# A change to a kernel

A Trainium2 kernel in Tile. Each change is traced through the code before it is run; then its result is given, and at the end why.

## The inputs

From the reference program:

~~~python
D_MODEL = 2048
BATCH = 1
SEQ = 256
DEPTH = 2
CHUNK = 64
Q_BLOCK = 128
N_MIXERS = 2
CONV_WIDTH = 31
N_HEADS = 16
QK_NOPE_DIM = 128
QK_ROPE_DIM = 64
V_HEAD_DIM = 128
Q_LORA_RANK = 512
KV_LORA_RANK = 512
D_FF = 4 * D_MODEL
ROPE_THETA = 10000.0
NORM_EPS = 1e-6
LN_EPS = 1e-5
N_CONV_LAYERS = (DEPTH + 1) // 2
N_MLA_LAYERS = DEPTH // 2
kernel_name = "hybrid_conformer_conv_mla_sqrelu_trunk"
_drawn_inputs = setup_inputs
def setup_inputs(seed: int = 0) -> dict:
    key = jax.random.key(seed)
    ks = iter(jax.random.split(key, 32))
    f32 = jnp.float32
    def dense(shape, fan_in):
        return jax.random.normal(next(ks), shape, f32) * (fan_in ** -0.5)
    def gain(shape):
        return 1.0 + 0.02 * jax.random.normal(next(ks), shape, f32)
    def bias(shape):
        return 0.02 * jax.random.normal(next(ks), shape, f32)
    Nc, Nm, D = N_CONV_LAYERS, N_MLA_LAYERS, D_MODEL
    x = jax.random.normal(next(ks), (BATCH, SEQ, D), f32)
    positions = jnp.broadcast_to(jnp.arange(SEQ, dtype=jnp.int32)[None, :], (BATCH, SEQ))
    return {
        "x": x,
        "positions": positions,
        "norm_mixer_g": gain((DEPTH, D)),
        "norm_mlp_g": gain((DEPTH, D)),
        "conv_w_pw1": dense((Nc, D, 2 * D), D),
        "conv_b_pw1": bias((Nc, 2 * D)),
        "conv_w_dw": dense((Nc, CONV_WIDTH, D), CONV_WIDTH),
        "conv_b_dw": bias((Nc, D)),
        "conv_ln_g": gain((Nc, D)),
        "conv_ln_b": bias((Nc, D)),
        "conv_w_pw2": dense((Nc, D, D), D),
        "conv_b_pw2": bias((Nc, D)),
        "mla_w_in": dense((Nm, D, Q_LORA_RANK + KV_LORA_RANK + QK_ROPE_DIM), D),
        "mla_q_norm_g": gain((Nm, Q_LORA_RANK)),
        "mla_kv_norm_g": gain((Nm, KV_LORA_RANK)),
        "mla_w_q_up": dense((Nm, Q_LORA_RANK, N_HEADS * (QK_NOPE_DIM + QK_ROPE_DIM)), Q_LORA_RANK),
        "mla_w_kv_up": dense((Nm, KV_LORA_RANK, N_HEADS * (QK_NOPE_DIM + V_HEAD_DIM)), KV_LORA_RANK),
        "mla_w_o": dense((Nm, N_HEADS * V_HEAD_DIM, D), N_HEADS * V_HEAD_DIM),
        "mlp_w1": dense((DEPTH, D, D_FF), D),
        "mlp_w2": dense((DEPTH, D_FF, D), D_FF),
        "final_norm_g": gain((D,)),
    }
def setup_inputs(seed=0):
    import zlib
    import numpy as np
    out = dict(_drawn_inputs(seed))
    spreads = {}
    factors = {'norm_mixer_g': 4.019,
     'conv_b_pw1': 4.105,
     'conv_ln_g': 3.94,
     'conv_ln_b': 4.626,
     'conv_b_pw2': 2.671,
     'mla_q_norm_g': 8.0,
     'mla_kv_norm_g': 8.0,
     'final_norm_g': 2.905}
    for name, (base, spread) in spreads.items():
        noise = np.random.default_rng([zlib.crc32(name.encode()), seed]).standard_normal(out[name].shape)
        drawn = base * np.exp(spread * noise) if base else spread * noise
        out[name] = __import__('jax').numpy.asarray(drawn.astype(out[name].dtype))
    for name, factor in factors.items():
        out[name] = (out[name] * factor).astype(out[name].dtype)
    return out
~~~

## The kernel

This version passes the check below. Parts that the changes do not touch are left out, as marked.

~~~python
import math
from contextlib import ExitStack
from fractions import Fraction
import concourse.bass as bass
import concourse.tile as tile
from concourse import mybir
from concourse._compat import with_exitstack
from concourse.masks import make_identity
F32 = mybir.dt.float32
F32R = mybir.dt.float32r
BF16 = mybir.dt.bfloat16
I32 = mybir.dt.int32
# ... lines 13 to 15 left out
P = 128
D = 2048
KC = D // P
T = 2
S = T * P
FF = 4 * D
NB = 512
NNB = D // NB
W = 31
PAD = W - 1
H = 16
DN = 128
# ... lines 28 to 32 left out
PARTS = 4
PAD_CONST = 24
PAD_VECS = 16
PAD_SMALL = 8
PAD_RIGHT = 40
PAD_XT = 16
PAD_ASIDE = 16
PAD_KV = 48
PAD_STATS = 48
PAD_O = 16
WB = 6
LOOK = WB // 2 - 1
LAST_PE = 18
BUT_ONE_PE = 8
SIDE = 2
LAST_SIDE = (3, 6, 6)
JOIN = 14
LEAD = 7
# ... lines 51 to 60 stand in the diff
EPS = 1e-6
LN_EPS = 1e-5
SCALE = (DN + DR) ** -0.5
NEG = -1.0e30
TWO_PI = 2.0 * math.pi
def two_pi_parts(n, bits=6):
    rest = Fraction("6.283185307179586476925286766559005768394338798750")
    parts, lsb = [], Fraction(1, 8)
    for _ in range(n):
        q = (rest // lsb) * lsb
        parts.append(float(q))
        rest -= q
        lsb /= 1 << bits
    return parts
PI_PARTS = two_pi_parts(9)
@with_exitstack
def trunk_kernel(
# ... lines 78 to 97 left out
    mlp_w1: bass.AP,
    mlp_w2: bass.AP,
# ... lines 100 to 102 left out
):
# ... lines 104 to 107 left out
    wpool = ctx.enter_context(tc.tile_pool(name="wpool", bufs=2))
    small = ctx.enter_context(tc.tile_pool(name="small", bufs=1))
    psum, psum_cx = {}, [ExitStack()]
    def repool(name, **banks):
        psum_cx[0].close()
        psum_cx[0] = ExitStack()
        psum.clear()
        for kind, n in banks.items():
            psum[kind] = psum_cx[0].enter_context(tc.tile_pool(name=kind + name, bufs=n, space=PSUM, reuse_waits="tile"))
# ... lines 117 to 123 left out
    def nm(s):
        uid[0] += 1
        return f"{s}_{uid[0]}"
    def acc_tile():
        return psum["acc"].tile([P, NB], F32, tag="acc", name=nm("acc"))
    def tr_tile():
        return psum["tr"].tile([P, NB], F32, tag="tr", name=nm("tr")) if "tr" in psum else acc_tile()
    def load(srcs, nj, pool=None):
        shape = [P, nj, sum(src.shape[-1] for src in srcs)]
        if pool is None:
            raw = wpool.tile(shape, F32, tag="raw", name=nm("raw"), bufs=3)
        else:
            raw = pool.tile(shape, F32, tag="more", name=nm("raw"), bufs=1)
        at = 0
        for src in srcs:
            nc.sync.dma_start(raw[:, :, at : at + src.shape[-1]], src)
            at += src.shape[-1]
        return raw
    def split_half(raw, h, eng):
        _, nj, cols = raw.shape
# ... lines 144 to 146 left out
        nc.scalar.activation(hi, raw[:, js, :], AF.Copy)
        eng.tensor_tensor(lo, raw[:, js, :], hi.bitcast(F32), op=ALU.subtract)
        return hi, lo
    def split(raw, eng):
        half = raw.shape[1] // 2
        parts = [split_half(raw, h, eng) for h in range(2)]
# ... lines 153 to 158 left out
    def rows(w, k0, nk, c0, n):
        return w[k0 * P : (k0 + nk) * P, c0 : c0 + n].rearrange(
            "(j p) n -> p j n", p=P
        )
# ... lines 163 to 166 left out
    def hi_part(ps, hi, scale=1.0):
        nc.scalar.activation(hi, ps, AF.Copy, scale=scale)
    def lo_part(ps, hi, lo, scale=None):
        if scale is None:
# ... lines 171 to 175 left out
    def rsqrt(ms, n, eps, name):
# ... lines 177 to 179 left out
        nc.vector.tensor_scalar(v, ms, scalar1=eps, scalar2=None, op0=ALU.add)
# ... lines 181 to 184 left out
        nc.vector.scalar_tensor_tensor(out=y, in0=t, scalar=1.5, in1=y, op0=ALU.add, op1=ALU.mult)
# ... lines 186 to 189 left out
    def keep_warm(src, n):
        pt = acc_tile()
        for i in range(n):
            nc.tensor.transpose(pt[:, i % 4 * P : (i % 4 + 1) * P], src, ident)
    def rms_rstd(ssq, n_parts, dim, name):
        ms = small.tile([P, T], F32, tag=f"ms{name}", name=nm("ms"))
        if n_parts > 1:
            nc.vector.tensor_reduce(ms, ssq, axis=AX.X, op=ALU.add)
# ... lines 198 to 201 left out
    def to_T(src, k0, hi, lo, gain, pt=None):
        pt = pt if pt is not None else tr_tile()
        for j in range(2):
            for t in range(T):
                nc.tensor.transpose(
                    pt[:, j * S + t * P : j * S + (t + 1) * P],
                    src[:, t, (k0 + j) * P : (k0 + j + 1) * P],
# ... lines 209 to 216 left out
    xs = main.tile([P, T, D], F32, name="xs")
    for h in range(2):
        for t in range(T):
            (nc.sync, nc.scalar)[t].dma_start(
                xs[:, t, h * (D // 2) : (h + 1) * (D // 2)],
                x[0, t * P : (t + 1) * P, h * (D // 2) : (h + 1) * (D // 2)],
# ... lines 223 to 229 left out
        at = 0
# ... lines 231 to 238 left out
        at = 0
# ... lines 240 to 242 left out
    n_vecs, n_vecs2 = (sum(r for _, r in v) for v in (vec_rows, vec_rows2))
# ... lines 244 to 249 left out
    def right_pool(name, bufs):
        xt_cx[0].close()
        xt_cx[0] = ExitStack()
        return xt_cx[0].enter_context(tc.tile_pool(name=name, bufs=bufs, side="right", reuse_waits="tile"))
    ctx.callback(lambda: xt_cx[0].close())
    def open_xt(name, pad=0):
        pool = right_pool(name, 1)
        xt[:] = [
            pool.tile([P, KC // NNB, 2 * S], F32R, name=nm("xt")) for _ in range(NNB)
# ... lines 259 to 261 left out
    xh = lambda k: xt[k // 4][:, k % 4, :S]
# ... lines 263 to 265 left out
    xh_kt = lambda k, t: xh(k)[:, t * P : (t + 1) * P]
    xl_kt = lambda k, t: xl(k)[:, t * P : (t + 1) * P]
    def residual_stage(last, gain, r_scale=None):
        ssq = small.tile([P, T, NNB], F32, tag="ssq", name=nm("ssq"), bufs=2) if last else None
        def add(n, ps, t):
            sl = slice(n * NB, (n + 1) * NB)
            if r_scale is None:
                nc.vector.tensor_tensor(xs[:, t, sl], ps[t], xs[:, t, sl], op=ALU.add)
            else:
                nc.vector.scalar_tensor_tensor(
                    out=xs[:, t, sl], in0=ps[t], scalar=r_scale[:, t : t + 1], in1=xs[:, t, sl],
                    op0=ALU.mult, op1=ALU.add,
                )
        def prepare(n, only=None):
            sl = slice(n * NB, (n + 1) * NB)
            if last:
                if gain is not None:
                    for j in range(2):
                        to_T(xs, 4 * n + 2 * j, xh, xl, gain)
                for t in range(T) if only is None else [only]:
                    nc.scalar.activation(spare[-1](), xs[:, t, sl], AF.Square, accum_out=ssq[:, t, n : n + 1])
        return ssq, add, prepare
    def product_A(w, k_lo, nk, hi, lo, add, prepare, blocks=range(NNB), due=(), finish=None, before=None):
        due = list(due)
        for n in blocks:
            ps = [acc_tile() for _ in range(T)]
            n_end = 3 if finish is not None and n == blocks[-1] else 0
# ... lines 293 to 297 left out
            for u in range(nk // 4):
                wjs.append(load_split([rows(w, k_lo + 4 * u, 4, n * NB, NB)], 4))
# ... lines 300 to 304 left out
                while due:
                    prepare(due.pop(0))
                if u == 0 and n_end:
                    before()
            if n_end:
                for t in range(T):
                    for u in range(nk // 4 - n_end, nk // 4):
                        products(u, t)
                    add(n, ps, t)
                    prepare(n, t)
                    finish(t)
            else:
                for t in range(T):
                    add(n, ps, t)
                due.append(n)
        while due:
            prepare(due.pop(0))
    NPAIR = FF // P // PARTS // 2
    A11, A22, A12, S3, S1, S2, S4 = range(7)
    class Unit:
# ... lines 325 to 332 stand in the diff
        return [hi, lo]
    def split_into(parts, src):
        nc.scalar.activation(parts[0], src, AF.Copy)
        nc.vector.tensor_tensor(parts[1], src, parts[0].bitcast(F32), op=ALU.subtract)
    def stream(chunks, todo, blocked, pool):
        units = list(dict.fromkeys(unit for unit, _ in chunks))
        raws, parts, homes = {}, {}, {}
        def start(home):
            if len(raws) < len(units):
                unit = units[len(raws)]
                homes[unit] = home
                raws[unit] = load([unit.src], unit.nj, home)
        done = [0]
        def next_step():
            if todo and (todo[0] not in blocked or blocked[todo[0]]()):
                todo.pop(0)()
        def prep():
            n = done[0]
            if n == len(chunks):
                return
# ... lines 353 to 363 stand in the diff
            start(home)
        for n, (unit, c) in enumerate(chunks):
            chunk = unit.chunks[c]
            while done[0] < min(n + WB, len(chunks)):
                for _ in range(2 if len(todo) > 4 else 1):
                    next_step()
                prep()
            if done[0] == len(chunks):
                for fn in todo[: 2 if n < len(chunks) - 1 else None]:
                    todo.remove(fn)
                    fn()
            chunk.run(parts[unit])
            if chunk.now is not None:
                chunk.now()
            todo += chunk.after
        while todo:
            todo.pop(0)()
# ... lines 381 to 387 stand in the diff
            return first_tiles.pop("f", None) or mp.tile([P, 8, P], F32, tag="W", name=nm("W"), bufs=1)
        def up_units(hs, q, p, extra):
            sevens = SEVENS[layer][q]
# ... lines 391 to 396 stand in the diff
                        split_into(parts[h], raw[:, 8 * h : 8 * h + 8, :])
                    def run(parts):
                        if not ps:
# ... lines 400 to 411 stand in the diff
                    def out():
                        if b == 0:
                            held["u"] = u_tile()
                        nc.scalar.activation(held["u"][:, b, :], ps[0], AF.Relu)
# ... lines 416 to 422 stand in the diff
                n_s[0] += 1
                v = held["u"]
                if p in sevens:
                    held["f"] = f = f_tile()
                    nc.scalar.activation(f[:, 0:4, :].rearrange("p (b t) n -> p b (t n)", b=2), v, AF.Square)
                    held["src"], shape = f[:, 1:8, :], [P, 7, P]
                else:
                    nc.scalar.activation(v, v, AF.Square)
                    held["src"], shape = v, [P, 2, S]
                held["hl"] = [mp.tile(shape, F32R, tag="s" + c, name=nm("s" + c), bufs=N_S) for c in "hl"]
            def forms():
                if p in sevens:
                    f = held["f"]
                    nc.vector.tensor_tensor(
                        f[:, 4:6, :], f[:, 0:1, :].broadcast_to([P, 2, P]), f[:, 1:3, :], op=ALU.subtract
                    )
                    nc.vector.tensor_tensor(f[:, 6, :], f[:, 1, :], f[:, 5, :], op=ALU.subtract)
                    nc.vector.tensor_tensor(f[:, 7, :], f[:, 3, :], f[:, 6, :], op=ALU.subtract)
            def part():
                hs[p] = held["hl"]
                split_into(hs[p], held["src"])
            blocked[square] = lambda: n_s[0] < N_S and not (p in sevens and sums_left)
            return [up_unit(b) for b in range(2)]
        def down_units(hs, q, n2, held, final):
            sevens = SEVENS[layer][q]
            last_seven = max(sevens)
            last_plain = max((p for p in range(NPAIR) if p not in sevens), default=None)
            last = q == PARTS - 1
            if last and not made_stage:
                made_stage.append(residual_stage(True, next_gain, r2))
            nssq, _, prepare = made_stage[0] if last else (None, None, None)
            na, nb = 2 * n2, 2 * n2 + 1
            ends = (1, nb), (1, na), (0, nb), (0, na)
            banks, seen = held
            outs = {(1, nb): "P2", (1, na): "Q3", (0, nb): "P4", (0, na): "Q0"}
            tail = last and n2 == NNB // 2 - 1 and finish is not None
            kept, kept_uv = [], []
            def xs_add(n, src, t):
                sl = slice(n * NB, (n + 1) * NB)
                nc.vector.scalar_tensor_tensor(
                    out=xs[:, t, sl], in0=src, scalar=r2[:, t : t + 1], in1=xs[:, t, sl], op0=ALU.mult, op1=ALU.add
                )
            def mm(name, sh, sl, mh, ml, stop):
# ... lines 466 to 468 left out
                seen.add(name)
            def plain(p, k, part, n, t):
                gh, gl = (a[:, k, t * P : (t + 1) * P] for a in hs[p])
                bs = n - na
                mm(outs[t, n], gh, gl, part[0][:, bs, :], part[1][:, bs, :], (last or (t, n) == (0, na)) and p == last_plain and k == 1)
            def early():
# ... lines 475 to 478 left out
                def second():
                    xs_add(nb, banks["P1"], 1)
# ... lines 481 to 484 left out
                def fourth():
                    sums_left.clear()
                    xs_add(na, u, 1)
                    xs_add(na, v, 0)
                return [first, second, third, fourth]
            def end():
                if not last:
                    xs_add(na, banks.pop("Q0"), 0)
                    seen.remove("Q0")
                    return
                for t, n in ((0, nb), (1, nb), (1, na), (0, na)):
                    xs_add(n, banks[outs[t, n]], t)
                pre.extend((prepare, n) for n in (na, nb))
            def finale():
                before(nssq)
                for t in range(T):
                    for n in (nb, na):
                        for p, parts in kept:
                            for k in range(2):
                                plain(p, k, parts[k], n, t)
# ... lines 505 to 507 left out
            def next_prepare():
                if pre:
                    fn, n = pre.pop(0)
                    fn(n)
            def plain_unit(p):
                def chunk(k):
                    def prep(raw, parts):
                        parts[k] = hi_lo(2)
                        split_into(parts[k], raw[:, k, :].rearrange("p (b n) -> p b n", b=2))
                    def run(parts):
                        if tail and p >= NPAIR - 3:
                            if k == 0:
                                kept.append((p, parts))
                            if p == last_plain and k == 1:
                                finale()
                            return
                        for t, n in ends:
                            plain(p, k, parts[k], n, t)
                    after = []
                    if p == NPAIR - 2 and last and n2 == NNB // 2 - 1:
                        after = [next_prepare]
                    if k == 1 and p == last_plain and not tail:
# ... lines 530 to 537 stand in the diff
                    def fn(parts):
                        for name, f, key, i in names:
                            part = parts[key]
                            mm(name, *gh_gl(f), part[0][:, i, :], part[1][:, i, :],
                               closing and (not last or name in ("P1", "Q5", "Q6", "Q7")))
                    return fn
                def close_one():
                    sums_left.append(n2)
                    kept_uv.append(mp.tile([P, 2, NB], F32, tag="W", name=nm("W"), bufs=1))
                    nc.scalar.activation(kept_uv[0][:, 0, :], banks["P1"], AF.Copy)
                def close_two():
                    for t, n in ((1, nb), (1, na)):
                        xs_add(n, banks[outs[t, n]], t)
                def close_four():
                    while todo and last:
                        todo.pop(0)()
                    first, *others = early()
                    if not last:
                        xs_add(nb, banks["P4"], 0)
# ... lines 557 to 584 stand in the diff
                    ),
                    Chunk(t13, run([("Q5", S1, "t13", 0), ("Q7", S3, "t13", 1)])),
                    Chunk(
                        t24, run([("Q6", S2, "t24", 0), ("P4", A22, "t24", 1)]),
                        now=(close_four if closing else leave if not last and n2 == q % 2 else None),
                    ),
# ... lines 591 to 598 stand in the diff
        with ExitStack() as cx:
            mp = cx.enter_context(tc.tile_pool(name=f"mp{layer}", bufs=1, reuse_waits="tile"))
            todo, chunks = [], []
            mp.tile([P, PAD_ASIDE], F32, name="pad_aside")
            aside = mp.tile([P, S], F32R, name="aside")
            mp.tile([P, 64 - PAD_ASIDE], F32, name="pad_aside2")
            spare.append(lambda: mp.tile([P, 2, NB], F32, tag="W", name=nm("W"), bufs=1)[:, 0, :])
            def norm():
                r = rms_rstd(ssq, NNB, D, "n")
# ... lines 608 to 643 stand in the diff
        cv = cx.enter_context(tc.tile_pool(name="cv", bufs=1, reuse_waits="tile"))
        cv2 = cx.enter_context(tc.tile_pool(name="cv2", bufs=2, reuse_waits="tile"))
        squares_to = cv.tile([P, NB], F32, name="squares_to")
        spare.append(lambda: squares_to)
        vecs_cv = cv.tile([P, n_vecs - 4 * KC], F32, name="vecs_cv")
        vecs2_cv = cv.tile([P, 2 * KC], F32, name="vecs2_cv")
        b_pw1 = vecs_cv[:, 0 : 2 * KC]
        b_dw = vecs_cv[:, 2 * KC : 3 * KC]
        ln_g = vecs2_cv[:, 0:KC]
        ln_b = vecs2_cv[:, KC : 2 * KC]
        g_q = vecs2[:, 0 : QR // P]
        g_kv = vecs2[:, QR // P :]
        NW = W * KC // 4
        w_dw = cv.tile([P, W * KC], F32, name="w_dw")
        vecs_rows = stage_rows(cv, vec_rows, nc.scalar)
        xn = cv.tile([P, T, D], F32, tag="tok", name="xn")
        b2 = cv.tile([P, D], F32, name="b2")
        cn = cv.tile([P, T, D], F32, tag="tok", name="cn")
# ... lines 662 to 665 left out
        UC = 2
        NU = UC * KC
        raws, wjs = {}, {}
        def conv_load(n):
            if n < NU:
                c, k = n // UC, n % UC * 8
                raws[n] = load(
                    [rows(conv_w_pw1[0], k, 8, c * P, P), rows(conv_w_pw1[0], k, 8, D + c * P, P)], 8
                )
            elif n < NU + KC // 2:
                raws[n] = load([rows(conv_w_pw2[0], 2 * (n - NU), 2, 0, 2 * NB)], 2)
        def conv_half(n, h):
            if n < NU + KC // 2:
                wjs[n, h] = split_half(raws[n], h, nc.gpsimd if 0 < n + h and (n, h) < (NU + 1, 1) else nc.vector)
# ... lines 680 to 682 left out
        def conv_w(n, j):
            half = raws[n].shape[1] // 2
            hi, lo = wjs[n, j // half]
            return hi[:, j % half, :], lo[:, j % half, :]
        def conv_mm(c, k0, nk=4):
            for k in range(k0, k0 + nk):
                wh, wl = conv_w(UC * c + k // 8, k % 8)
                for b in range(2):
                    bs = slice(b * P, (b + 1) * P)
                    o = pss[c][b][:, :S]
                    nc.tensor.matmul(o, wh[:, bs], xh(k), start=k == 0, stop=False)
                    nc.tensor.matmul(o, wh[:, bs], xl(k), start=False, stop=False)
                    nc.tensor.matmul(o, wl[:, bs], xh(k), start=False, stop=k == KC - 1)
# ... lines 696 to 699 left out
        def sum_tile():
            return psum["sum"].tile([P, NB], F32, tag="sum", name=nm("sum"))
# ... lines 702 to 705 left out
        def glu(c):
# ... lines 707 to 709 left out
            va, ga = pss.pop(c)
            nc.scalar.activation(sg, ga[:, :S], AF.Sigmoid, bias=b_pw1[:, KC + c : KC + c + 1])
            if c == KC - 1:
                nc.vector.scalar_tensor_tensor(
                    out=ub[:, PAD:], in0=va[:, :S], scalar=b_pw1[:, c : c + 1], in1=sg, op0=ALU.add, op1=ALU.mult
# ... lines 715 to 719 left out
        def product(c, w):
            pr = cv2.tile([P, S], F32, tag="tp", name=nm("tp"), bufs=sum(LAST_SIDE))
            nc.scalar.activation(pr, ubs[c][:, w : w + S], AF.Copy, scale=tap(c, w))
            return pr
        def diag(c, w):
# ... lines 725 to 729 left out
            nc.scalar.activation(dg, ident, AF.Copy, scale=tap(c, w))
# ... lines 731 to 733 left out
        def last_products(w0, w1):
            for w in range(w0, w1):
# ... lines 736 to 738 left out
        def but_one_products():
            but_one_sum.append(acc_tile()[:, :S])
# ... lines 741 to 745 left out
        def start_sum(c):
# ... lines 747 to 753 left out
            else:
                pcs[c] = acc_tile()[:, :S]
                o = sum_tile()[:, :S]
                last_sum.append(o)
# ... lines 758 to 763 left out
        def side_sum(c):
            ps = sides[c]
            step = 1
            while step < len(ps):
                for i in range(0, len(ps) - step, 2 * step):
                    nc.gpsimd.tensor_tensor(ps[i], ps[i], ps[i + step], op=ALU.add)
                step *= 2
        def dve_tap(c):
            w = left[c].pop(0)
            out = pcs[c]
            if w is None:
                nc.vector.tensor_tensor(out, out, sides[c][0], op=ALU.add)
                return
            if c == KC - 1 and w == LAST_PE + n_side(c):
                nc.vector.tensor_scalar(
                    out, ubs[c][:, w : w + S], scalar1=tap(c, w), scalar2=b_dw[:, c : c + 1],
                    op0=ALU.mult, op1=ALU.add,
                )
                return
            if not left[c]:
                if c >= KC - 2:
                    half = cv2.tile([P, S], F32, tag="half", name=nm("half"), bufs=1)
                    nc.vector.scalar_tensor_tensor(
                        out=half, in0=ubs[c][:, w : w + S], scalar=tap(c, w), in1=out, op0=ALU.mult, op1=ALU.add
                    )
                    nc.vector.tensor_tensor(ca_part(c), (last_sum if c == KC - 1 else but_one_sum)[0], half, op=ALU.add)
                    return
                out = ca_part(c)
            nc.vector.scalar_tensor_tensor(
                out=out, in0=ubs[c][:, w : w + S], scalar=tap(c, w), in1=pcs[c], op0=ALU.mult, op1=ALU.add
            )
        def dve_taps(c, fill):
            n, last = 0, turns.get("last")
            lead = 0 if c in (0, KC - 1) else LEAD
            while sum(len(v) for v in left.values()) > rest(c):
# ... lines 799 to 801 left out
                if ready[-1] == KC - 1 and len(left[KC - 1]) == 1 and len(ready) > 1:
                    ready.pop()
                k = next((k for k in ready[:2] if k != last), None)
                if fill and (k is None or n >= FILL_AT[c == KC - 1]):
                    fill.pop(0)()
                if k is None:
                    k = ready[0]
                if c == KC - 1 and k == c and len(left[c]) == 1:
                    while fill:
                        fill.pop(0)()
# ... lines 812 to 818 left out
                last = turns["last"] = k
                n += 1
            while fill:
                fill.pop(0)()
# ... lines 823 to 831 left out
        def ln_stats(c):
            fill = []
            if c % 2 == 1:
                ct = cts[c // 2]
                for t in range(T):
                    fill.append(
                        lambda t=t: nc.vector.bn_stats(stats[:, t, c // 2, :], ct[:, t * S : (t + 1) * S])
                    )
                fill.append(lambda: nc.scalar.activation(
                    cn[:, :, (c - 1) * P : (c + 1) * P], ct.rearrange("p (t n) -> p t n", t=T), AF.Copy
                ))
            return fill
# ... lines 844 to 846 left out
        for i in range(4):
            w_rows.append(cv.tile([P, P], F32, tag="stage", name=nm("stage"), bufs=6))
# ... lines 849 to 853 left out
        with tc.manual_schedule():
            warm(AF.Sqrt)
            xst = cv.tile([P, NNB, 6], F32, name="xst")
# ... lines 857 to 859 left out
            for h in range(2):
                hs = slice(h * D // 2, (h + 1) * D // 2)
                nc.scalar.activation(xn[:, 1, hs], xs[:, 1, hs], AF.Square, accum_out=xsq[:, h : h + 1])
            for n in range(NNB):
                nc.vector.bn_stats(xst[:, n, :], xs[:, 0, n * NB : (n + 1) * NB])
            turn((vecs, vecs_cv), vecs_rows)
            keep_warm(xs[:, 1, D - P :], N_WARM)
            nc.vector.bn_aggr(xmv, xst.rearrange("p a b -> p (a b)"))
            nc.vector.tensor_tensor(ms0[:, 0:1], xmv[:, 0:1], xmv[:, 0:1], op=ALU.mult)
            nc.vector.tensor_tensor(ms0[:, 0:1], ms0[:, 0:1], xmv[:, 1:2], op=ALU.add)
            nc.vector.tensor_scalar(
                ms0[:, 1:2], xsq[:, 0:1], scalar1=xsq[:, 1:2], scalar2=1.0 / D, op0=ALU.add, op1=ALU.mult
            )
            r0 = rsqrt(ms0, T, EPS, "n")
            def norm0(n):
                for t in range(T):
                    nc.vector.tensor_scalar(
                        xn[:, t, n * NB : (n + 1) * NB], xs[:, t, n * NB : (n + 1) * NB],
                        scalar1=r0[:, t : t + 1], scalar2=None, op0=ALU.mult,
                    )
            def turn0(n):
                for j in range(2):
                    pt = acc_tile() if n == 2 else sum_tile() if n == 1 or j == 1 else None
                    to_T(xn, 4 * n + 2 * j, xh, xl, g_mix[0], pt)
            for n in range(NNB):
# ... lines 885 to 890 left out
            pss[0] = [acc_tile() for _ in range(2)]
# ... lines 892 to 906 left out
            for c in range(1, KC + 1):
# ... lines 908 to 912 left out
                fill = ln_stats(c - 4 if c < KC else KC - 3) if c > 3 else []
                fill, copies = fill[:T], fill[T:]
# ... lines 915 to 992 left out
            for m in range(NP):
# ... lines 994 to 997 left out
                for j in range(2):
# ... lines 999 to 1001 left out
                    wh, wl = conv_w(NU + m, j)
# ... lines 1003 to 1014 left out
        ssq, add, prepare = residual_stage(True, g_mlp[0])
# ... lines 1016 to 1020 left out
    with tc.tile_pool(name="rt", bufs=1, reuse_waits="tile") as rt:
# ... lines 1022 to 1030 left out
        MAGIC = 1.5 * 2.0**23
# ... lines 1032 to 1035 left out
        def turns(dst, src, unit):
            nc.vector.tensor_scalar(
                dst, src, scalar1=1.0 / (TWO_PI * unit), scalar2=MAGIC, op0=ALU.mult, op1=ALU.add
# ... lines 1039 to 1071 left out
    with ExitStack() as cx:
        at = cx.enter_context(tc.tile_pool(name="at", bufs=1, reuse_waits="tile"))
# ... lines 1074 to 1087 left out
        HG = 4
# ... lines 1089 to 1093 left out
        units, pieces = [], {}
        def unit(key, srcs, shape):
# ... lines 1096 to 1104 left out
        def q_units(g):
            hs = slice(g * HG, (g + 1) * HG)
# ... lines 1107 to 1121 left out
        raws, parts = {}, {}
        def u_load(n):
            if n < len(units):
                srcs, shape = units[n]
                raw = raws[n] = wpool.tile(shape, F32, tag="raw", name=nm("raw"), bufs=3)
# ... lines 1127 to 1150 left out
        at.tile([P, PAD_KV], F32, name="pad_kv")
# ... lines 1152 to 1192 left out
        def kv_piece(g, i, c):
# ... lines 1194 to 1200 left out
            if c < 2:
                o = po[:, :S]
                ns = slice(c * (DN + DV), c * (DN + DV) + DN)
                for j in range(NJ):
                    wh, wl = w_at(key, j)
# ... lines 1206 to 1209 left out
            else:
# ... lines 1211 to 1213 left out
                for j in range(NJ):
                    wh, wl = (a.rearrange("p (h n) -> p h n", h=2)[:, :, DN:] for a in w_at(key, j))
                    mm3(o, kvh[:, j, ts], kvl[:, j, ts], wh, wl, j == 0, j == NJ - 1)
                nc.vector.tensor_copy(vvs[g][:, t, 2 * i * DV : 2 * (i + 1) * DV], po[:, : 2 * DV])
        def qn_piece(g, i):
# ... lines 1219 to 1225 left out
            for j in range(NJ):
                wh, wl = w_at(key, j)
# ... lines 1228 to 1231 left out
        def qp_piece(g, t):
# ... lines 1233 to 1236 left out
            for j in range(NJ):
                wh, wl = w_at(key, j)
# ... lines 1239 to 1257 left out
        def qp_turn(g, m):
# ... lines 1259 to 1268 left out
            hs = slice(2 * m, 2 * m + 2)
            o = pt.rearrange("p (i n) -> p i n", i=2)
            nc.scalar.activation(qpAs[g][:, hs, :], o, AF.Copy)
            nc.scalar.activation(qpB[g % 2][:DR, hs, :], o[:DR], AF.Copy)
# ... lines 1273 to 1304 left out
        def weights(h):
            pr, zs = prs[h], zss.pop(h)
# ... lines 1307 to 1310 left out
        def weights_turn(h):
            pr = prs.pop(h)
# ... lines 1313 to 1316 left out
            nc.scalar.activation(pT, pt[:, : 3 * P], AF.Copy)
        def values(h):
            g, i = divmod(h, HG)
            pT = pTs.pop(h)
# ... lines 1321 to 1329 left out
        def o_piece(k):
            m, j = divmod(k, 2)
            if k == 0:
                ps_o.extend([[acc_tile() for _ in range(T)] for _ in range(2)])
            start_unit(("o", m), j)
            wh, wl = w_at(("o", m), j)
            for b in range(2):
                bs = slice(b * NB, (b + 1) * NB)
                for t in range(T):
                    mm3(ps_o[b][t], oh_kt(k, t), ol_kt(k, t), wh[:, bs], wl[:, bs], k == 0, k == H - 1)
        with tc.manual_schedule():
# ... lines 1341 to 1347 left out
            ps = [[acc_tile() for _ in range(2)] for _ in range(T)]
            for k in range(KC):
# ... lines 1350 to 1352 left out
                if k in (4, 8):
                    due.pop(0)()
                if k == KC - 4:
                    r = rms_rstd(ssq, NNB, D, "n")
                wh, wl = w_at(("kv", u), j)
                for t in range(T):
                    for i in range(2):
                        ns = slice(i * NKV, (i + 1) * NKV)
                        mm3(ps[t][i][:, :NKV], xh_kt(k, t), xl_kt(k, t), wh[:, ns], wl[:, ns], k == 0, k == KC - 1)
            for t in range(T):
                for i in range(2):
                    nc.scalar.activation(
                        ckv[:, t, i * NKV : (i + 1) * NKV], ps[t][i][:, :NKV], AF.Copy, scale=r[:, t : t + 1]
                    )
            ps = [acc_tile() for _ in range(T)]
            for k in range(KC):
# ... lines 1369 to 1372 left out
                wh, wl = w_at(("q", u), j)
                for t in range(T):
                    mm3(ps[t], xh_kt(k, t), xl_kt(k, t), wh, wl, k == 0, k == KC - 1)
                if k == 0:
                    sq = squares(ckv, KR)
                if k == 3:
                    normed(ckv, KR, sq)
                    kps = []
                    for t in range(T):
# ... lines 1382 to 1387 left out
                        kps.append(hhl.rearrange("p a b -> p (a b)").bitcast(F32))
# ... lines 1389 to 1392 left out
                if k == 13:
# ... lines 1394 to 1397 left out
                    nc.scalar.activation(kpA, pt[:, :S], AF.Copy)
                    nc.scalar.activation(kpB[:DR, :], pt[:DR, S:], AF.Copy)
            cq = at.tile([P, T, QR], F32, tag="cx", name="cq")
            for t in range(T):
                nc.scalar.activation(cq[:, t, :], ps[t], AF.Copy, scale=r[:, t : t + 1])
            sq = squares(cq, QR)
            gp.append(right_pool("gp", 2))
# ... lines 1405 to 1428 left out
            for g in range(NG):
                for i in range(HG):
                    h = g * HG + i
                    n = -(-len(work) // (HG - i))
                    todo, work = work[:n], work[n:]
                    scores(h)
                    piece(todo.pop(0))
                    prefetch(1)
                    piece(todo.pop(0))
# ... lines 1438 to 1445 left out
                    for w in todo:
# ... lines 1447 to 1461 left out
        ssq, add, prepare = residual_stage(True, g_mlp[1])
        for b in range(2):
            for t in range(T):
                add(b, ps_o[b], t)
        product_A(mla_w_o[0], 0, H, oh_kt, ol_kt, add, prepare, range(2, NNB), range(2))
    fin = {}
    def load_gain():
        fp = right_pool("fin", 1)
        fin["g"] = gf = fp.tile([P, D], F32, name="gf")
        nc.scalar.dma_start(gf, final_norm_g.rearrange("(a n) -> a n", a=1).partition_broadcast(P))
    def gained(t, n):
        sl = slice(n * NB, (n + 1) * NB)
        nc.vector.tensor_tensor(xs[:, t, sl], xs[:, t, sl], fin["g"][:, sl], op=ALU.mult)
    def finish(ssq, t):
# ... lines 1476 to 1479 left out
        n = NNB - 1
        nc.vector.scalar_tensor_tensor(
            out=part[t], in0=ssq[:, t, n : n + 1], scalar=1.0 / D, in1=part[t], op0=ALU.mult, op1=ALU.add
        )
        n = NNB - 2
        nc.vector.tensor_scalar(v, ssq[:, t, n : n + 1], scalar1=1.0 / D, scalar2=part[t], op0=ALU.mult, op1=ALU.add)
# ... lines 1486 to 1488 left out
        nc.vector.tensor_scalar(q, q, scalar1=-0.5, scalar2=1.5, op0=ALU.mult, op1=ALU.add)
        nc.vector.tensor_tensor(y, y, q, op=ALU.mult)
        for n in range(NNB):
            ob = xs[:, t, n * NB : (n + 1) * NB]
            if n >= NNB // 2:
                nc.vector.scalar_tensor_tensor(
                    out=ob, in0=ob, scalar=y, in1=fin["g"][:, n * NB : (n + 1) * NB], op0=ALU.mult, op1=ALU.mult
                )
            else:
                nc.scalar.activation(ob, ob, AF.Copy, scale=y)
            nc.sync.dma_start(out[0, t * P : (t + 1) * P, n * NB : (n + 1) * NB], ob)
    part = []
    def before(ssq):
        for t in range(T):
            m = small.tile([P, 1], F32, tag="msp", name=nm("msp"), bufs=2)
            nc.vector.tensor_reduce(m, ssq[:, t, : NNB // 2], axis=AX.X, op=ALU.add)
            nc.vector.tensor_scalar(m, m, scalar1=1.0 / D, scalar2=EPS, op0=ALU.mult, op1=ALU.add)
            part.append(m)
            for n in range(NNB // 2):
                gained(t, n)
    mlp(1, ssq, None, finish, before, load_gain)
_INS = [
    "x", "positions", "norm_mixer_g", "norm_mlp_g", "conv_w_pw1", "conv_b_pw1", "conv_w_dw", "conv_b_dw",
    "conv_ln_g", "conv_ln_b", "conv_w_pw2", "conv_b_pw2", "mla_w_in", "mla_q_norm_g", "mla_kv_norm_g",
    "mla_w_q_up", "mla_w_kv_up", "mla_w_o", "mlp_w1", "mlp_w2", "final_norm_g",
]
def kernel(**inputs):
    import numpy as np
    import concourse.bacc as bacc
    from concourse.bass_utils import run_bass_kernel_spmd
# ... lines 1519 to 1524 stand in the diff
        args.append(nc.dram_tensor(f"in_{name}", a.shape, mybir.dt.from_np(a.dtype), kind="ExternalInput").ap())
    args.append(nc.dram_tensor("out_0", (1, S, D), F32, kind="ExternalOutput").ap())
    with tile.TileContext(nc) as tc:
        trunk_kernel(tc, *args)
    r = run_bass_kernel_spmd(nc, [arrays], core_ids=[0])
    return r.results[0]["out_0"]
~~~

## The check

Each version is built for the chip and then run in the instruction-level simulator with its race detector on. The run must end, and the outputs must be finite and agree with the reference within bounds. A version can fail by a data race, a semaphore race, a deadlock, NaN or inf, wrong values, a read of memory that it has not written, or a refusal by the build. The simulator fills memory that was never written with NaN and refuses most reads of bytes that still belong to an earlier tile. Tile gives a tile its slot at its first write; tiles of one tag take their slots in the order in which the code first writes them, while other ready work may be reordered; a deadlock over slots is found when the kernel is built.

## Change 1, to the kernel above

~~~diff
--- before.py
+++ after.py
@@ -51,10 +51,9 @@
 REST = (16, 18, 22)
 LAST_REST = (20, 16, 0)
 FILL_AT = (5, 15)
-ORDERS = "ST" * 8, "TS" * 8
-N_S, N_U = 10, 4
-SEVENS = tuple((tuple(range(8)),) * 3 + (last,) for last in ((0, 2, 4), (0, 2)))
-MADE = tuple((range(8),) * 3 + (last,) for last in ((0, 2, 1, 3, 4, 5, 6, 7),) * 2)
+AHEAD = 10
+N_S, N_U = 9, 3
+SEVENS = tuple((tuple(range(8)),) * 3 + (last,) for last in ((0, 1, 2, 4), (0, 2, 4)))
 N_WARM = 14
 N_WARM_LN = (4, 20, 6)
 TOKENS_AT = 3
@@ -325,8 +324,8 @@
         def __init__(self, src, nj, chunks):
             self.src, self.nj, self.chunks = src, nj, chunks
     class Chunk:
-        def __init__(self, prep, run, after=(), now=None, ahead=None):
-            self.prep, self.run, self.after, self.now, self.ahead = prep, run, after, now, ahead
+        def __init__(self, prep, run, after=(), now=None):
+            self.prep, self.run, self.after, self.now = prep, run, after, now
     def hi_lo(n):
         hi = wpool.tile([P, n, NB], F32R, tag="hi", name=nm("hi"), bufs=WB)
         lo = wpool.tile([P, n, NB], F32R, tag="lo", name=nm("lo"), bufs=WB)
@@ -353,11 +352,6 @@
             done[0] += 1
             unit, c = chunks[n]
             unit.chunks[c].prep(raws[unit], parts.setdefault(unit, {}))
-            if done[0] < len(chunks):
-                unit, c = chunks[done[0]]
-                if unit.chunks[c].ahead is not None:
-                    unit.chunks[c].ahead(raws[unit])
-                unit, c = chunks[n]
             if c == unit.last_read:
                 start(homes[unit])
         for home in (None, None, None, pool):
@@ -381,7 +375,7 @@
     def mlp(layer, ssq, next_gain, finish=None, before=None, last_w1=None):
         w1, w2 = mlp_w1[layer], mlp_w2[layer]
         r2 = small.tile([P, T], F32, tag="r2", name=nm("r2"), bufs=2)
-        made_stage, pre, first_tiles, blocked, n_s, sums_left = [], [], {}, {}, [0], []
+        made_stage, pre, first_tiles, blocked, n_s, sums_left, fills = [], [], {}, {}, [0], [], []
         def u_tile():
             return first_tiles.pop("u", None) or mp.tile([P, 2, S], F32, tag="U", name=nm("U"), bufs=N_U)
         def f_tile():
@@ -391,6 +385,7 @@
             held = {}
             def up_unit(b):
                 ps = []
+                follows = (q * NPAIR + p) * 2 + b > AHEAD
                 def chunk(h):
                     def prep(raw, parts):
                         parts[h] = [a.rearrange("p a (j n) -> p (a j) n", n=P) for a in hi_lo(2)]
@@ -400,12 +395,12 @@
                             ps.append(acc_tile()[:, :S])
                         wh, wl = parts.pop(h)
                         o = ps[0]
-                        xh_k = lambda k: xh(k) if k or (q, p, b) == (0, MADE[layer][0][0], 0) else aside
+                        xh_k = lambda k: aside if k == 0 and follows else xh(k)
                         for low in (h, 1 - h):
                             for j in range(8):
                                 k = 8 * h + j
                                 if low:
-                                    nc.tensor.matmul(o, wl[:, j, :], xh_k(k), start=False, stop=False)
+                                    nc.tensor.matmul(o, wl[:, j, :], xh(k), start=False, stop=False)
                                 else:
                                     nc.tensor.matmul(o, wh[:, j, :], xh_k(k), start=k == 0, stop=False)
                                     nc.tensor.matmul(o, wh[:, j, :], xl(k), start=False, stop=k == KC - 1)
@@ -416,7 +411,8 @@
                     if h == 0:
                         return Chunk(prep, run)
                     return Chunk(prep, run, [square, forms, part] + extra if b == 1 else [], now=out)
-                unit = Unit(rows(w1, 0, KC, ((q * NPAIR + p) * 2 + b) * P, P), KC, [chunk(h) for h in range(2)])
+                src = w1[(q * NPAIR + p) * 2 + b].rearrange("p (k n) -> p k n", n=P)
+                unit = Unit(src, KC, [chunk(h) for h in range(2)])
                 unit.last_read = 1
                 return unit
             def square():
@@ -530,8 +526,8 @@
                         return Chunk(prep, run, now=end)
                     return Chunk(prep, run, after)
                 return [chunk(k) for k in range(2)], 1
-            def seven_unit(p):
-                x, tt = [], []
+            def seven_unit(p, src):
+                tt = []
                 gh_gl = lambda f: (a[:, f, :] for a in hs[p])
                 closing = final and p == last_seven
                 def run(names):
@@ -557,28 +553,30 @@
                     todo[:0] = [first, *others]
                 def leave():
                     n_s[0] -= 1
-                def sums(raw):
-                    x.append(raw.rearrange("p j (b n) -> p (j b) n", b=2))
-                    tt.extend(mp.tile([P, 2, NB], F32, tag=c, name=nm(c), bufs=1) for c in ("T", "V"))
-                    nc.vector.tensor_tensor(
-                        tt[0], x[0][:, 0:1, :].broadcast_to([P, 2, NB]), x[0][:, 1:3, :], op=ALU.add
-                    )
+                def fill():
+                    tt.append(mp.tile([P, 2, NB], F32, tag="T", name=nm("T"), bufs=2))
+                    nc.gpsimd.dma_start(tt[0], src[:, 0:1, :].broadcast_to([P, 2, NB]))
+                    nc.gpsimd.dma_start(tt[0], src[:, 1:3, :], accum_op=ALU.add)
+                fills.append(fill)
                 def one(raw, parts):
                     parts["one"] = hi_lo(1)
-                    split_into(parts["one"], x[0][:, 1:2, :])
-                    nc.vector.tensor_tensor(tt[1][:, 0, :], tt[0][:, 0, :], x[0][:, 2, :], op=ALU.add)
+                    tt.append(mp.tile([P, 2, NB], F32, tag="V", name=nm("V"), bufs=1))
+                    split_into(parts["one"], raw[:, 0:1, :])
+                    nc.vector.tensor_tensor(tt[1][:, 0, :], tt[0][:, 0, :], raw[:, 1, :], op=ALU.add)
                 def two(raw, parts):
                     parts["two"] = hi_lo(2)
-                    split_into(parts["two"], x[0][:, 2:4, :])
-                    nc.vector.tensor_tensor(tt[1][:, 1, :], tt[1][:, 0, :], x[0][:, 3, :], op=ALU.add)
+                    split_into(parts["two"], raw[:, 1:3, :])
+                    nc.vector.tensor_tensor(tt[1][:, 1, :], tt[1][:, 0, :], raw[:, 2, :], op=ALU.add)
                 def t13(raw, parts):
                     parts["t13"] = hi_lo(2)
                     split_into(parts["t13"], tt[0])
+                    if fills:
+                        fills.pop(0)()
                 def t24(raw, parts):
                     parts["t24"] = hi_lo(2)
                     split_into(parts["t24"], tt[1])
                 return [
-                    Chunk(one, run([("P1", A11, "one", 0)]), now=close_one if closing else None, ahead=sums),
+                    Chunk(one, run([("P1", A11, "one", 0)]), now=close_one if closing else None),
                     Chunk(
                         two, run([("Q3", S4, "two", 0), ("P2", A12, "two", 1)]),
                         now=close_two if closing and not last else None,
@@ -591,8 +589,13 @@
                 ], 1
             made = []
             for p in range(NPAIR):
-                chunks, last_read = seven_unit(p) if p in sevens else plain_unit(p)
-                unit = Unit(rows(w2, 2 * (q * NPAIR + p), 2, na * NB, 2 * NB), 2, chunks)
+                src = w2[q * NPAIR + p, n2]
+                if p in sevens:
+                    chunks, last_read = seven_unit(p, src.rearrange("p (i n) -> p i n", n=NB))
+                    unit = Unit(src[:, NB:].rearrange("p (i n) -> p i n", n=NB), 3, chunks)
+                else:
+                    chunks, last_read = plain_unit(p)
+                    unit = Unit(src.rearrange("p (j n) -> p j n", j=2), 2, chunks)
                 unit.last_read = last_read
                 made.append(unit)
             return made
@@ -608,36 +611,35 @@
                 nc.vector.tensor_tensor(r2, r, r, op=ALU.mult)
             def put(unit, cs=None):
                 chunks.extend((unit, c) for c in (range(len(unit.chunks)) if cs is None else cs))
-            def ups(hs, q):
-                end = norm if q == 0 else last_w1 if q == PARTS - 1 else None
-                return [
-                    unit for p in MADE[layer][q]
-                    for unit in up_units(hs, q, p, [end] if p == MADE[layer][q][-1] and end is not None else [])
-                ]
-            hs, run = {}, ({}, set())
-            for unit in ups(hs, 0):
-                put(unit)
+            extras = {
+                (0, 1): [lambda: second_copy()],
+                (0, AHEAD // 2 - 1): [norm],
+                (PARTS - 1, NPAIR - 1): [last_w1] if last_w1 is not None else [],
+            }
+            def second_copy():
+                nc.scalar.activation(aside, xh(0).bitcast(F32), AF.Copy)
+            hs = [{} for _ in range(PARTS)]
+            tiles = [
+                unit for q in range(PARTS) for p in range(NPAIR)
+                for unit in up_units(hs[q], q, p, extras.get((q, p), []))
+            ]
+            pairs, run = [], ({}, set())
             for q in range(PARTS):
-                now, hs = hs, {}
-                more = ups(hs, q + 1) if q < PARTS - 1 else []
                 for n2 in ((0, 1) if q % 2 else (1, 0)):
                     final = q == PARTS - 1 or n2 == 1 - q % 2
-                    units = down_units(now, q, n2, run, final)
-                    sevens = [p for p in SEVENS[layer][q]]
-                    plain = [p for p in range(NPAIR) if p not in sevens]
-                    if more:
-                        for c in ORDERS[not final]:
-                            put(more.pop(0) if c == "T" else units[(sevens if c == "S" else plain).pop(0)])
-                        if not final:
-                            assert not more and not sevens and not plain
-                    else:
-                        for unit in units:
-                            put(unit)
+                    pairs += down_units(hs[q], q, n2, run, final)
                     if final:
                         run = ({}, set())
+            for _ in range(AHEAD):
+                put(tiles.pop(0))
+            while pairs:
+                if tiles:
+                    put(tiles.pop(0))
+                put(pairs.pop(0))
             with tc.manual_schedule():
-                nc.scalar.activation(aside, xh(0).bitcast(F32), AF.Copy)
                 first_tiles.update(u=u_tile(), f=f_tile())
+                for _ in range(2):
+                    fills.pop(0)()
                 stream(chunks, todo, blocked, mp)
             return made_stage[0][0], [lambda fn=fn, n=n: fn(n) for fn, n in pre]
     with ExitStack() as cx:
@@ -1519,6 +1521,11 @@
     nc = bacc.Bacc("TRN2", target_bir_lowering=False, num_devices=1, dynamic_dma_scratch_size=1024)
     arrays, args = {}, []
     given = {name: np.ascontiguousarray(inputs[name]) for name in _INS}
+    w1, w2 = given["mlp_w1"], given["mlp_w2"]
+    w1 = w1.reshape(2, KC, P, FF // P, P).transpose(0, 3, 2, 1, 4)
+    w2 = w2.reshape(2, FF // P // 2, 2, P, NNB // 2, 2, NB).transpose(0, 1, 4, 3, 2, 5, 6)
+    given["mlp_w1"] = np.ascontiguousarray(w1).reshape(2, FF // P, P, D)
+    given["mlp_w2"] = np.ascontiguousarray(w2).reshape(2, FF // P // 2, NNB // 2, P, 4 * NB)
     given["inv_freq"] = (10000.0 ** (-np.arange(0, DR, 2, dtype=np.float64) / DR)).astype(np.float32)[None, :]
     for name, a in given.items():
         arrays[f"in_{name}"] = a
~~~

### Trace

1. The diff, in order.
 - Constants: `AHEAD = 10` replaces `ORDERS`/`MADE`. `N_S` goes 10 to 9 and `N_U` 4 to 3. The last entries of `SEVENS` become (0,1,2,4) and (0,2,4).
 - `Chunk` and `prep` lose `ahead`.
 - `mlp` gains the list `fills`. `up_unit` gains `follows`, and `aside` is used only for k == 0 high products of tiles above 10.
 - w1 source: `w1[i]` viewed as [P,16,128].
 - `seven_unit`: tag T gets bufs=2 and is filled by two gpsimd DMAs, the second accumulating. Tag V is taken in `one`. Raw shrinks to [P,3,512].
 - w2 source: `w2[q * NPAIR + p, n2]`.
 - Order: ten up tiles, then tile and pair in turn. `second_copy` and `norm` become extras. Two fills run before `stream`.
 - Host: w1 and w2 are laid out anew.

2. Host layout. w1 becomes [2, 64, P, 16*128], where entry (c, p, k, n) is row k*128+p, column c*128+n. The view "p (k n)" gives [P,16,128], as `rows` did. w2 becomes [2, 32, 2, P, (j b n)], so item i = 2j+b is the old `x[0][:, i, :]`. With raw = items 1..3, `one` splits item 1 and adds item 2, and `two` splits items 2,3 and adds item 3. T holds items 0+1 and 0+2, as before. The values agree. The raw tile is 6 KiB where the largest stays 8 KiB.

3. Space. T adds 4096 B. One fewer `sh` and `sl` frees 2*3584 B, and one fewer U frees 2048 B. The net is 5120 B less. This closes.

4. Fills. Can a T slot be asked for before it is free? Fills 0 and 1 run before the stream. Fill k+2 is popped in `t13` of seven k, after `split_into(parts["t13"], tt[0])`. The other reader, `one`, came earlier. `fills` is appended in the order of `pairs`, so `tt[0]` exists before `one` of that unit, and V is `tt[1]`. V of k is first written after `t24` of k-1. The accumulating DMA is issued from gpsimd, which the Trainium skill's DMA page makes the one engine for accumulate. That page also says two DMAs of one queue are not ordered and need a completion wait. Both write the same tile `tt[0]`, so Tile's dependency tracking supplies that wait. Nothing open is left in slot order. Each fill has 256 runs of 2 KiB, about 16 data descriptors per engine. What `dynamic_dma_scratch_size=1024` allows is not stated by the Trainium skill, so it is not counted as a fault.

5. `aside`. The first reader is tile 11 (`follows` is index > 10). `second_copy` is queued behind pair 1, at tile 3, and four more units pass before tile 7 even ends. It is popped well before tile 11, so the write precedes the read.

6. Are activations of the squared pair ready when used? The loop puts tile 10+m immediately before pair unit m. Pair index G = 8q+p is complete with tile 2G+1. Its first use is unit 16q+p, preceded by tile 16q+p+10, and 16q+2p+1 does not exceed that for p up to 7. At p = 7, q = 0: tile 15 stands before unit 5, and two whole seven units plus two tiles pass before unit 7. Three steps fit.

7. Does `n_s[0] < N_S` block? Square G needs pairs up to G-9 to have left. For G = 9, pair 0 leaves at unit 8's `t24`. Tile 19 stands before unit 9, so it is free by then. For G = 15, pair 6 leaves at unit 14; tile 31 stands before unit 21. For G = 8, n_s is 8 < 9. U of G+3 is first written at tile 2G+6, long after square G. Neither reduced count stalls.

8. Tag "W" in `mp` has bufs=1 and is shared by `f_tile()` and by `kept_uv` in `close_one`. The only guard is `blocked[square]`, which holds a seven's square back while `sums_left` is nonempty. It stops a square begun after `close_one`. Can one begin just before it and be unfinished?

9. Take q = 0. The n2 order is (1, 0), and for n2 = 1 `final` is `n2 == 1 - q % 2`, true. `last_seven` is 7, so unit 7 is closing and its chunk 0 carries `now=close_one`. The item ahead of unit 7 is tile 17 (10 popped first, then 10 before unit 0, so 17 before unit 7). Tile 17 is odd, b = 1, the second half of pair 8 (q = 1, p = 0), which is in `SEVENS[layer][1]`.

10. The stream by hand. Let n be tile 17's chunk h = 1. After its run, `out` writes U and `todo += chunk.after` appends `square, forms, part`. Pair 7's three steps came after tile 15, and about ten chunks since then have drained them, so todo has length 3. At n+1 `done[0]` is n+6 and the bound is n+7, giving one trip of the while. `2 if len(todo) > 4 else 1` gives one step. `square` is admitted: n_s is 8, `sums_left` is empty. It takes `f = f_tile()`, tag W, and ScalarE writes `f[:, 0:4, :]`.

11. Still at n+1: `chunk.run` issues P1, then `close_one()` runs. `sums_left.append(n2)` comes too late. `kept_uv.append(mp.tile([P, 2, NB], F32, tag="W", ... bufs=1))` and `nc.scalar.activation(kept_uv[0][:, 0, :], banks["P1"], AF.Copy)` ask for the only W slot. The slot belongs to `f` of pair 8. Its remaining accesses are `forms` on VectorE and, through `held["src"]`, `part`, whose `split_into` starts with a ScalarE copy. Both are still in todo and are issued at n+2 and n+3, behind the `close_one` copy.

12. Is there a way out? The stream stands under `tc.manual_schedule()`, so ScalarE's stream keeps the written order, and the Trainium skill's PSUM page gives the ScalarE queue as strict FIFO. The copy into `kept_uv` waits for the release of `f`. That release waits for `part`'s ScalarE copy, which stands after the waiting copy. That is a cycle.

13. Does the earlier order meet it too? There the final pass ran "ST"*8: before the eighth S stood the seventh T, a b = 0 tile with nothing in `after`. The sixth T's square was held back by `blocked[square]`, n_s standing at the old `N_S` of 10, so its pair had not taken W. The cycle comes from the parity of the new interleaving. It recurs at unit 16q+7 for q = 1, 2, where tile 16q+17 is again odd.

14. Weighing. Layout, space, T and V slots, `aside`, and the s and U counts close. The W slot cycle at unit 7 of layer 0 depends on no timing, only on program order, and is met when the build allocates slots. The remaining doubt is whether the manual schedule could lift `part` above the copy. The forecast is a deadlock over the W slot, found at build.

Verdict before the run: it deadlocks (chance of passing: 9 in 100).

### Result

The version deadlocked.

~~~text
DeadlockException: Deadlock detected!
Tile T_746_5474 (needed by I-5475, InstDMACopy from kernel.py::558) is waiting for a slot of tag 'T' of pool 'mp0' (bufs=2); all of that tag's slots are held by T_707_5250, T_725_5356.
Tile W_737_5436 (needed by I-5437, InstActivation from kernel.py::543) is waiting for a slot of tag 'W' of pool 'mp0' (bufs=1); all of that tag's slots are held by W_731_5423.
Tile raw_743_5462 (needed by I-5463, InstDMACopy from kernel.py::138) is waiting for a slot of tag 'more' of pool 'mp0' (bufs=1); all of that tag's slots are held by raw_704_5238.
If the tiles on a line above must be live at the same time, raise bufs= for their tag or give some of them another tag.
  line 1534, in kernel: with tile.TileContext(nc) as tc:
~~~

## Trying a fix

Steps 10 to 12 found it: W_737, the `kept_uv` tile, waits for W_731, pair 8's `f`; the T and raw waits follow. `close_one` must first issue `forms` and `part`. Likewise, by the printed bank names, `Q0` likely takes tile 62's PSUM bank, so tiles must precede plain units.

~~~diff
--- before.py
+++ after.py
@@ -539,4 +539,6 @@
                     return fn
                 def close_one():
+                    while todo:
+                        todo.pop(0)()
                     sums_left.append(n2)
                     kept_uv.append(mp.tile([P, 2, NB], F32, tag="W", name=nm("W"), bufs=1))
@@ -634,5 +636,5 @@
                 put(tiles.pop(0))
             while pairs:
-                if tiles:
+                for _ in range(len(tiles) if pairs[0].nj == 2 else min(1, len(tiles))):
                     put(tiles.pop(0))
                 put(pairs.pop(0))
~~~

Draining leaves W free before the copy in program order; `n_s` is then 8 against `N_S` of 9, so no skipped guard bites, and no space is added. Seven product banks plus one for a tile fill PSUM until `Q0` opens; by then every tile has now run. The s count stays at most 8 in the last quarter and U drains between pairs. The remaining risk lies in the accumulating DMAs, their scratch, and left-out bank lines. Chance of passing: 71 in 100.

The patched version passed the check.

The run confirms that the drain in `close_one` clears the cycle; the patched version was not run on a chip. The drain cures the fault and gives up the spread of `forms` and `part` over later chunks. The second hunk, untested alone and resting on left-out bank lines, moves up tiles 62 and 63, and 60 to 63 in layer 1. Its "must" is more than the run shows. "`n_s` is then 8" is false: `n_s[0] += 1` has made it 9. At unit 7 the drain still skips no guard, because only `forms` and `part` are left in `todo`, and `blocked` names neither.

## Why change 1 failed

The rule comes from the message and the code: with `bufs=1`, a slot's last access must not be written behind a waiter on the same ordered engine. Before the change, a first-half tile with nothing in `after` stood ahead of the closing seven, and the square of the last finished pair was still held back by `n_s[0] < N_S`, so it had not taken the W slot. The change to the last entries of `SEVENS` concerns only q = 3, so it does not bring about the cycle at unit 7.

On a chip. The build stops while the instructions are being ordered, so no program exists and nothing reaches a chip.

The trace in hindsight. The forecast was right, by the true cause. Steps 10 and 11 decided it and hold: one trip of the `while`, todo length 3, so one step, then `close_one` on an occupied slot. Step 4 has one slip: a fill is two DMAs of a [P, 2, 512] tile, and its 256 runs of 2 KiB and 16 descriptors per engine count the first DMA, not the whole fill.

Step 12 rested on a guess that `tc.manual_schedule()` keeps written order, and step 14 left that open; the deadlock bears it out for this build. The recurrence at units 23 and 39 (step 13) was not reached by the failing build; the patched version keeps that interleaving there, and the drain in `close_one` covers it. The trace did not count PSUM banks in the last quarter, where the try saw a likely second shortage; no run showed it.

To carry over. When a change reinterleaves units in a manually ordered stream, walk the step queue at each place where a new tile asks for a tag whose slots may all be held, as with `bufs=1`, and check that a current holder can be released: none of its remaining accesses may be ordered behind the new tile's first write. A guard that only stops later takers does not cover a holder already in progress.
